# A change to a kernel

A Trainium2 kernel in raw Bass. Each change is traced through the code before it is run; then its result is given, and at the end why.

## The inputs

From the reference program:

~~~python
D_MODEL = 1024
BATCH = 1
SEQ = 1024
DEPTH = 2
N_EVEN = (DEPTH + 1) // 2
N_ODD = DEPTH // 2
POOL_WIDTH = D_MODEL // 2
POOL_WINDOWS = (2, 4, 8, 16)
POOL_GROUPS = len(POOL_WINDOWS)
POOL_GROUP_DIM = POOL_WIDTH // POOL_GROUPS
DIFF_WIDTH = D_MODEL // 2
DIFF_HEAD_DIM = 64
DIFF_HEADS = DIFF_WIDTH // (2 * DIFF_HEAD_DIM)
EVEN_INNER = POOL_WIDTH + DIFF_WIDTH
EVEN_IN_COLS = POOL_WIDTH + 3 * DIFF_WIDTH + EVEN_INNER
EVEN_SPLITS = (POOL_WIDTH, POOL_WIDTH + DIFF_WIDTH, POOL_WIDTH + 2 * DIFF_WIDTH, POOL_WIDTH + 3 * DIFF_WIDTH)
ATTN_BLOCK = 128
RET_HEADS = 8
RET_KEY_DIM = D_MODEL // RET_HEADS
RET_VAL_DIM = D_MODEL // RET_HEADS
RET_QK = RET_HEADS * RET_KEY_DIM
RET_INNER = RET_HEADS * RET_VAL_DIM
RET_IN_COLS = 2 * RET_QK + 2 * RET_INNER
RET_SPLITS = (RET_QK, 2 * RET_QK, 2 * RET_QK + RET_INNER)
RET_CHUNK = 128
EPS = 1e-6
kernel_name = "hybrid_pool_diffattn_retention_gated"
_drawn_inputs = setup_inputs
def setup_inputs(seed: int = 0) -> dict:
    key = jax.random.key(seed)
    ks = jax.random.split(key, 24)
    f32 = jnp.float32
    nrm = lambda k, shape, scale: jax.random.normal(k, shape, f32) * scale
    E, O = N_EVEN, N_ODD
    return {
        "x": jax.random.normal(ks[0], (BATCH, SEQ, D_MODEL), f32),
        "even_ln": 1.0 + nrm(ks[1], (E, D_MODEL), 0.05),
        "even_w_in": nrm(ks[2], (E, D_MODEL, EVEN_IN_COLS), D_MODEL ** -0.5),
        "even_pool_w": nrm(ks[3], (E, POOL_GROUPS, POOL_GROUP_DIM, POOL_GROUP_DIM), POOL_GROUP_DIM ** -0.5),
        "even_pool_scale": 1.0 + nrm(ks[4], (E, POOL_WIDTH), 0.1),
        "even_q_gain": 1.0 + nrm(ks[5], (E, DIFF_HEAD_DIM), 0.05),
        "even_k_gain": 1.0 + nrm(ks[6], (E, DIFF_HEAD_DIM), 0.05),
        "even_lam_q1": nrm(ks[7], (E, DIFF_HEAD_DIM), 0.1),
        "even_lam_k1": nrm(ks[8], (E, DIFF_HEAD_DIM), 0.1),
        "even_lam_q2": nrm(ks[9], (E, DIFF_HEAD_DIM), 0.1),
        "even_lam_k2": nrm(ks[10], (E, DIFF_HEAD_DIM), 0.1),
        "even_head_gain": 1.0 + nrm(ks[11], (E, 2 * DIFF_HEAD_DIM), 0.05),
        "even_w_out": nrm(ks[12], (E, EVEN_INNER, D_MODEL), EVEN_INNER ** -0.5),
        "odd_ln": 1.0 + nrm(ks[13], (O, D_MODEL), 0.05),
        "odd_w_in": nrm(ks[14], (O, D_MODEL, RET_IN_COLS), D_MODEL ** -0.5),
        "odd_norm_g": 1.0 + nrm(ks[15], (O, RET_INNER), 0.05),
        "odd_norm_b": nrm(ks[16], (O, RET_INNER), 0.02),
        "odd_w_out": nrm(ks[17], (O, RET_INNER, D_MODEL), RET_INNER ** -0.5),
    }
def setup_inputs(seed=0):
    import zlib
    import numpy as np
    out = dict(_drawn_inputs(seed))
    spreads = {}
    factors = {'even_q_gain': 3.042,
     'even_k_gain': 2.947,
     'even_lam_k1': 33.104,
     'even_lam_q2': 8.0,
     'even_lam_k2': 31.451,
     'even_head_gain': 2.743,
     'odd_norm_b': 6.076,
     'even_lam_q1': 8.0,
     'odd_norm_g': 2.935}
    for name, (base, spread) in spreads.items():
        noise = np.random.default_rng([zlib.crc32(name.encode()), seed]).standard_normal(out[name].shape)
        drawn = base * np.exp(spread * noise) if base else spread * noise
        out[name] = __import__('jax').numpy.asarray(drawn.astype(out[name].dtype))
    for name, factor in factors.items():
        out[name] = (out[name] * factor).astype(out[name].dtype)
    return out
~~~

## The kernel

This version passes the check below. Parts that the changes do not touch are left out, as marked.

~~~python
import concourse.bass as bass
from concourse import mybir
from contextlib import ExitStack
import math
D = 1024
SEQ = 1024
P = 128
KT = D // P
NB = SEQ // P
HALF = 512
AH = 4
PG = 4
RH = 8
EPS = 1e-6
LAM_INIT = 0.8 - 0.6 * math.exp(0.0)
NEG = -1e30
OUT0 = 4 * AH + 2 * PG
IN1 = OUT0 + D // P
OUT1 = IN1 + 4 * RH
TILES = OUT1 + D // P
PHASE_TILE = (0, OUT0, IN1, OUT1)
K_ORDER = ([*range(KT)], [4, 5, 6, 7, 3, 2, 1, 0], [*range(KT)], [*range(KT)])
COLS = dict(g0=(0, 8), g1=(8, 8), pool_scale=(16, 4), q_gain=(20, 1), k_gain=(21, 1), head_gain=(22, 1),
            norm_g=(23, 8), norm_b=(31, 8), lam=(39, 256))
N_COLS = 295
CONST = dict(ident=(0, 128), causal=(128, 128), zeta=(256, 8), xi=(264, 8), decay=(272, 8),
             undecay=(280, 8), maps=(288, 2), ones=(290, 1), inv_count=(291, 64))
N_CONST = 355
Z_LAG = 3
def retention_tile(h, b):
    if h < Z_LAG:
        return 2 * IN1 + 6 * h + b - 2 if b >= 2 else None
    if h < RH:
        return 2 * IN1 + 6 * Z_LAG + 8 * (h - Z_LAG) + b
    return 2 * IN1 + 6 * Z_LAG + 8 * (RH - Z_LAG) + b if b < 2 * Z_LAG else None
def score_parts(b):
    keys = P * (b + 1)
    return [(c, min(HALF, keys - c)) for c in range(0, keys, HALF)]
def turn_parts(b):
    return [(k, min(4, b + 1 - k)) for k in range(0, b + 1, 4)]
def block_before(a, b, lag):
    n = NB * a + b - lag
    return (n // NB, n % NB) if 0 <= n < AH * NB else None
def numbered(keys):
    keys = list(keys)
    assert len(set(keys)) == len(keys)
    return {k: i + 1 for i, k in enumerate(keys)}
SCORES = numbered(("score", a, b, m, i) for a in range(AH) for b in range(NB) for m in range(2)
                  for i in range(len(score_parts(b))))
BLOCKS = numbered((a, b) for a in range(AH) for b in range(NB))
def turn_steps():
    for h in range(AH + 1):
        for b in range(NB):
            if h == 0 and b == 2:
                yield ("stat", 0)
            if h == 0 and b == 3:
                yield from [("rms", 0, 0), ("rms", 0, 1)]
            if b == 2 and h >= 2:
                yield from [("headout", h - 2, 0), ("headout", h - 2, 1)]
            if h < AH:
                if b == 4:
                    yield ("qstat", h)
                if b == 5:
                    yield ("kstat", h)
                if b == 6:
                    yield from [("qnorm", h, 0), ("qnorm", h, 1)]
                if b == 7:
                    yield from [("knorm", h, 0), ("knorm", h, 1), ("v", h, 0), ("v", h, 1)]
            if block_before(h - 1, b, 1):
                a1, b1 = block_before(h - 1, b, 1)
                for i in range(len(turn_parts(b1))):
                    yield ("probs", a1, b1, i)
    for j in range(2 * PG + 1):
        if j == 0:
            for i in range(len(turn_parts(NB - 1))):
                yield ("probs", AH - 1, NB - 1, i)
        if j == 2:
            yield from [("headout", AH - 1, 0), ("headout", AH - 1, 1)]
        if j == 2 * PG or (j >= 3 and j % 2):
            i = PG - 1 if j == 2 * PG else (j - 3) // 2
            yield from [("pool", i, 0), ("pool", i, 1)]
    for h in range(RH + 1):
        for b in range(NB):
            if h == 0 and b == 4:
                yield ("stat", 1)
            if h == 0 and b == 5:
                yield from [("rms", 1, 0), ("rms", 1, 1)]
            if b == 5 and h >= 1:
                yield from [("ry", h - 1, 0), ("ry", h - 1, 1)]
            if b == 6 and h < RH:
                yield from [("rk", h, 0), ("rk", h, 1)]
            if b == 7 and h < RH:
                yield from [("rv", h, 0), ("rv", h, 1)]
TURN = numbered(turn_steps())
POWERS = numbered(
# ... lines 96 to 99 left out
WIDE = numbered([("stat", 0)] + [(c, h) for h in range(AH) for c in "qk"] + [("stat", 1)])
GATES = numbered([("head", a) for a in range(AH)] + [("pool",)] + [("ret", a) for a in range(RH)])
RET_STEPS = ("scores0", "scores1", "add0", "add1", "out0", "out1")
def ret_step(a, name):
    return len(RET_STEPS) * a + RET_STEPS.index(name) + 1
def build_trunk(nc, xT, w_stream, cols_in, const_in, dist_in, pool_w_in, x1T, outT):
    fp32, f32r = mybir.dt.float32, mybir.dt.float32r
    ACT, ALU, AX = mybir.ActivationFunctionType, mybir.AluOpType, mybir.AxisListType
    with ExitStack() as ctx:
        def sb(name, shape, dt=fp32):
            return ctx.enter_context(nc.sbuf_tensor(name, shape, dt))
        def sem(name):
            return ctx.enter_context(nc.semaphore(name))
# ... lines 113 to 120 left out
        pool_w = sb("pool_w", [P, PG, P])
        rms = sb("rms", [P, SEQ])
        rms_col = sb("rms_col", [P, NB])
        rms_sq = sb("rms_sq", [P, NB])
        squares = sb("squares", [P, SEQ])
        square_ring = sb("square_ring", [P, 2, HALF])
        wide = sb("wide", [P, NB, P])
        qT = sb("qT", [P, 2, SEQ])
        kT = sb("kT", [P, 2, SEQ])
        vT = sb("vT", [P, SEQ])
        v = sb("v", [P, 2, NB, P])
        alibi = sb("alibi", [P, SEQ])
        probs = sb("probs", [P, 2, 2, SEQ])
        probsT = sb("probsT", [P, NB, P])
        head_out = sb("head_out", [P, NB, P])
        head_norm = sb("head_norm", [P, NB, P])
        junk_act = sb("junk_act", [P, P])
# ... lines 138 to 157 left out
        def col(name, i=0, n=1):
            at, _ = COLS[name]
            return cols[:, at + i:at + i + n]
        def con(name, i=0, n=1):
            at, _ = CONST[name]
            return const[:, at + i:at + i + n]
        ident, causal = con("ident", 0, P), con("causal", 0, P)
        def chunks(ap):
            return ap.rearrange("p (n d) -> p n d", n=NB)
        r_qT, r_kT, r_v = qT[:, 0, :], kT[:, 0, :], v[:, 0]
        k_hat, r_state = chunks(probs[:, 0, 0, :]), chunks(probs[:, 0, 1, :])
        masked, y = chunks(probs[:, 1, 0, :]), chunks(probs[:, 1, 1, :])
        z_now = head_norm[:, :, :].rearrange("p n d -> p (n d)")
        z_last = head_out[:, :, :].rearrange("p n d -> p (n d)")
        residual = probs[:, 1].rearrange("p m (i s) -> p (m i) s", s=HALF)
        u_raw, window_sum = qT[:, 0, :], (kT[:, 0, :], v[:, 0].rearrange("p n d -> p (n d)"))
        bank = [ctx.enter_context(nc.psum_tensor(f"bank{i}", [P, HALF], fp32)) for i in range(8)]
        ps_proj, ps_turn, ps_score, ps_out = bank[0:2], bank[2:4], bank[4:7], bank[7]
        ps_ret = dict(scores0=bank[4], scores1=bank[5], add0=bank[6], add1=bank[7], out0=bank[4], out1=bank[5])
        s_cols = sem("s_cols")
        s_small = sem("s_small")
        s_x = [[sem(f"s_x{k}_{f}") for f in range(2)] for k in range(KT)]
# ... lines 180 to 189 left out
        s_proj = sem("s_proj")
        s_placed = [sem(f"s_placed{f}") for f in range(2)]
        s_turn = sem("s_turn")
# ... lines 193 to 196 left out
        s_wide = sem("s_wide")
# ... lines 198 to 207 left out
        s_comb = sem("s_comb")
        s_av = sem("s_av")
        s_kept = sem("s_kept")
        s_hnorm = sem("s_hnorm")
        s_pool = sem("s_pool")
# ... lines 213 to 215 left out
        s_y = sem("s_y")
        s_mix = sem("s_mix")
        def z_buffer(h, b):
            return z_last if b in (2, 3) else z_now
        def placed(t, f):
            return s_placed[f], t + 1
        def turned(key):
            n = TURN[key] - 1
            return s_turned[n % 2], n // 2 + 1
        def ready(phase, k, f):
            if phase == 0:
                return s_x[k][f], 16
            if phase == 1:
                return turned(("headout", k - PG, f) if k >= PG else ("pool", PG - 1 - k, f))
            if phase == 2:
                return placed(OUT0 + k, f)
            return s_mix, 2 * k + f + 1
        def half(f):
            return slice(f * HALF, (f + 1) * HALF)
        def tok(n):
            return slice(n * P, (n + 1) * P)
        block = ctx.enter_context(nc.Block())
        @block.sync
        def _(sp):
            xT_v = xT.rearrange("(k p) s -> p k s", p=P)
            x1_v = x1T.rearrange("(k p) s -> p k s", p=P)
            out_v = outT.rearrange("(k p) s -> p k s", p=P)
            def load_weights(t):
                if t >= 2:
                    sp.wait_ge(s_wlo, t - 1)
                sp.dma_start(w_raw[:, t % 2], w_stream[t]).then_inc(s_raw[t % 2], 16)
            load_weights(0)
            for f in range(2):
                for k in range(KT):
                    sp.dma_start(state[:, k, half(f)], xT_v[:, k, half(f)]).then_inc(s_x[k][f], 16)
            load_weights(1)
            for t in range(2, TILES + 4):
                if t < TILES:
                    load_weights(t)
                for layer, first, source in ((0, OUT0, xT_v), (1, OUT1, x1_v)):
                    d = t - 2 - first
                    if 0 <= d < KT:
                        if layer and d == 0:
                            sp.wait_ge(s_x1, 16 * 2 * KT)
                        for f in range(2):
                            slot = 2 * (d % 2) + f
                            if d >= 2:
                                sp.wait_ge(*placed(first + d - 2, f))
                            else:
                                sp.wait_ge(s_turn, TURN[("ry", RH - 1, 1) if layer else ("probs", AH - 1, NB - 1, 1)])
                            sp.dma_start(residual[:, slot, :], source[:, d, half(f)]).then_inc(s_res[slot], 16)
                    e = d - 2
                    if 0 <= e < KT:
                        for f in range(2):
                            sp.wait_ge(*placed(first + e, f))
                            if layer:
                                sp.dma_start(out_v[:, e, half(f)], state[:, e, half(f)]).then_inc(s_out, 16)
                            else:
                                sp.dma_start(x1_v[:, e, half(f)], state[:, e, half(f)]).then_inc(s_x1, 16)
            sp.wait_ge(s_out, 16 * 2 * KT)
        @block.gpsimd
        def _(pool):
            nc.gpsimd.memset(minus_half[:], -0.5).then_inc(s_half, 1)
            pool.wait_ge(s_half, 1)
            def argument(key):
                if key[0] in ("head", "group"):
                    return s_powin, key[1] + 1 + (AH if key[0] == "group" else 0)
                return turned(key if key[0] == "stat" else (key[0] + "stat", key[1]))
            for key, i in POWERS.items():
                n = 16 if key[0] in ("q", "k") else NB
                pool.wait_ge(*argument(key))
                nc.gpsimd.tensor_tensor(pow_out[:, i % 2, 0:n], pow_in[:, 0:n], minus_half[:, 0:n],
                                        ALU.pow).then_inc(s_pow, 1)
        @block.tensor
        def _(pe):
            def project(n):
                t, f = n // 2, n % 2
                if f == 0:
                    pe.wait_ge(s_whi, t + 1)
                    pe.wait_ge(s_wlo, t + 1)
                if t >= 1:
                    pe.wait_ge(*placed(t - 1, f))
                phase = sum(t >= first for first in PHASE_TILE) - 1
                for i, k in enumerate(K_ORDER[phase]):
                    if t in PHASE_TILE:
                        pe.wait_ge(s_xlo, 2 * KT * phase + KT * f + i + 1)
                    nc.tensor.matmul(ps_proj[f][:], w_hi[:, t % 2, k], x_hi[:, k, half(f)], start=(i == 0), stop=False)
                    nc.tensor.matmul(ps_proj[f][:], w_hi[:, t % 2, k], x_lo[:, k, half(f)], start=False, stop=False)
                    last = nc.tensor.matmul(ps_proj[f][:], w_lo[:, t % 2, k], x_hi[:, k, half(f)],
                                            start=False, stop=(i == KT - 1))
                last.then_inc(s_proj, 1)
            def turn_bank(key):
                n = TURN[key] - 1
                if n >= 2:
                    pe.wait_ge(s_turned[n % 2], n // 2)
                return ps_turn[n % 2]
            def turn4(key, source):
                into = turn_bank(key)
                for i in range(4):
                    last = nc.tensor.transpose(into[:, tok(i)], source(i), ident)
                last.then_inc(s_turn, 1)
            def turn_wide(name, *rest, column):
                pe.wait_ge(s_wide, WIDE[column])
                for f in range(2):
                    turn4((name, *rest, f), lambda i: wide[:, 4 * f + i, :])
            def token_stats(layer):
                pe.wait_ge(s_acc, 2 * KT * (layer + 1))
                into = turn_bank(("stat", layer))
                for n in range(NB):
                    last = nc.tensor.matmul(into[:, n:n + 1], squares[:, tok(n)], con("ones"), start=True, stop=True)
                last.then_inc(s_turn, 1)
            def head_stats(name, h, squared):
                pe.wait_ge(s_sqh, squared)
                into = turn_bank((name, h))
                for n in range(NB):
                    last = nc.tensor.matmul(into[:, 2 * n:2 * n + 2], squares[:, tok(n)], con("maps", 0, 2),
                                            start=True, stop=True)
                last.then_inc(s_turn, 1)
            def scores(a, b):
                if b == 0:
                    pe.wait_ge(*turned(("knorm", a, 1)))
                for m in range(2):
                    rows = slice(64 * m, 64 * m + 64)
                    for i, (c, n) in enumerate(score_parts(b)):
                        step = SCORES["score", a, b, m, i]
                        if step > 3:
                            pe.wait_ge(s_biased, step - 3)
                        nc.tensor.matmul(ps_score[(step - 1) % 3][:, 0:n], qT[rows, a % 2, tok(b)],
                                         kT[rows, a % 2, c:c + n], start=True, stop=True).then_inc(s_score, 1)
            def turn_probs(a, b):
                pe.wait_ge(s_comb, BLOCKS[a, b])
                for i, (k0, n) in enumerate(turn_parts(b)):
                    into = turn_bank(("probs", a, b, i))
                    for j in range(n):
                        last = nc.tensor.transpose(into[:, tok(j)], probs[:, b % 2, 0, tok(k0 + j)], ident)
                    last.then_inc(s_turn, 1)
            def values(a, b):
                pe.wait_ge(*turned(("probs", a, b, len(turn_parts(b)) - 1)))
                if BLOCKS[a, b] > 1:
                    pe.wait_ge(s_kept, BLOCKS[a, b] - 1)
                for k in range(b + 1):
                    last = nc.tensor.matmul(ps_out[:, 0:P], probsT[:, k, :], v[:, a % 2, k, :],
                                            start=(k == 0), stop=(k == b))
                last.then_inc(s_av, 1)
            def turn_head_output(a):
                pe.wait_ge(s_hnorm, a + 1)
                for f in range(2):
                    turn4(("headout", a, f), lambda i: head_norm[:, 4 * f + i, :])
            for h in range(AH + 1):
                for b in range(NB):
                    if h == 0 and b == 2:
                        pe.wait_ge(s_small, 48)
                    if h >= 1 and b:
                        scores(h - 1, b)
                    if block_before(h - 1, b, 2):
                        values(*block_before(h - 1, b, 2))
                    if h >= 1 and not b:
                        scores(h - 1, b)
                    project(8 * h + b)
                    if h == 0 and b == 2:
                        token_stats(0)
                    if h == 0 and b == 3:
                        turn_wide("rms", 0, column=("stat", 0))
                    if h >= 2 and b == 2:
                        turn_head_output(h - 2)
                    if h < AH and b == 4:
                        head_stats("qstat", h, 2 * h + 1)
                    if h < AH and b == 5:
                        head_stats("kstat", h, 2 * h + 2)
                    if h < AH and b == 6:
                        turn_wide("qnorm", h, column=("q", h))
                    if h < AH and b == 7:
                        turn_wide("knorm", h, column=("k", h))
                        pe.wait_ge(*placed(4 * h + 2, 1))
                        for f in range(2):
                            turn4(("v", h, f), lambda i: vT[:, tok(4 * f + i)])
                    if block_before(h - 1, b, 1):
                        turn_probs(*block_before(h - 1, b, 1))
            for j in range(2 * PG + 1):
                if j < 2:
                    values(AH - 1, NB - 2 + j)
                if j < 2 * PG:
                    project(8 * (AH + 1) + j)
                if j == 0:
                    turn_probs(AH - 1, NB - 1)
                if j == 2:
                    turn_head_output(AH - 1)
                if j == 2 * PG or (j >= 3 and j % 2):
                    i = PG - 1 if j == 2 * PG else (j - 3) // 2
                    pe.wait_ge(s_pool, i + 1)
                    for f in range(2):
                        nc.tensor.matmul(turn_bank(("pool", i, f))[:], pool_w[:, PG - 1 - i, :],
                                         probs[:, 0, i % 2, half(f)], start=True, stop=True).then_inc(s_turn, 1)
            for n in range(2 * OUT0, 2 * IN1):
                project(n)
            for h in range(RH + 1):
                a = h - 1
                for b in range(NB):
                    if h >= 1 and b == 0:
                        pe.wait_ge(*placed(retention_tile(a, 7) // 2, 1))
                        if a >= 1:
                            pe.wait_ge(s_y, a)
                        for g in range(2):
                            for n in range(4 * g, 4 * g + 4):
                                last = nc.tensor.matmul(ps_ret[f"scores{g}"][:, tok(n % 4)], r_kT[:, tok(n)],
                                                        r_qT[:, tok(n)], start=True, stop=True)
                            last.then_inc(s_ret, 1)
                        pe.wait_ge(*turned(("rk", a, 1)))
                        pe.wait_ge(*turned(("rv", a, 1)))
                        for g in range(2):
                            if a >= 1:
                                pe.wait_ge(s_state, 2 * (a - 1) + g + 1)
                            for n in range(4 * g, min(4 * g + 4, NB - 1)):
                                last = nc.tensor.matmul(ps_ret[f"add{g}"][:, tok(n % 4)], k_hat[:, n, :],
                                                        r_v[:, n, :], start=True, stop=True)
                            last.then_inc(s_ret, 1)
                    if h >= 1 and b == 2:
                        for g in range(2):
                            pe.wait_ge(s_mask, 2 * a + g + 1)
                            pe.wait_ge(s_state, 2 * a + g + 1)
                            for n in range(4 * g, 4 * g + 4):
                                into = ps_ret[f"out{g}"][:, tok(n % 4)]
                                last = nc.tensor.matmul(into, masked[:, n, :], r_v[:, n, :], start=True, stop=(n == 0))
                                if n:
                                    last = nc.tensor.matmul(into, r_qT[:, tok(n)], r_state[:, n - 1, :],
                                                            start=False, stop=True)
                            last.then_inc(s_ret, 1)
                    if h >= 1 and b == 5 and h == RH:
                        pe.wait_ge(s_y, h)
                        for f in range(2):
                            turn4(("ry", a, f), lambda i: y[:, 4 * f + i, :])
                    n = retention_tile(h, b)
                    if n is not None:
                        project(n)
                    if h == 0 and b == 4:
                        token_stats(1)
                    if h == 0 and b == 5:
                        turn_wide("rms", 1, column=("stat", 1))
                    if h >= 1 and b == 5 and h < RH:
                        pe.wait_ge(s_y, h)
                        for f in range(2):
                            turn4(("ry", a, f), lambda i: y[:, 4 * f + i, :])
                    if h < RH and b == 6:
                        pe.wait_ge(*placed(retention_tile(h, 3) // 2, 1))
                        for f in range(2):
                            turn4(("rk", h, f), lambda i: r_kT[:, tok(4 * f + i)])
                    if h < RH and b == 7:
                        pe.wait_ge(*placed(retention_tile(h, 5) // 2, 1))
                        for f in range(2):
                            turn4(("rv", h, f), lambda i: vT[:, tok(4 * f + i)])
            for n in range(2 * OUT1, 2 * TILES):
                project(n)
        @block.scalar
        def _(act):
            act.dma_start(cols[:], cols_in).then_inc(s_cols, 16)
            for into, source in ((const, const_in), (alibi, dist_in), (pool_w, pool_w_in)):
                act.dma_start(into[:], source).then_inc(s_small, 16)
            def weights_hi(t):
                if t < TILES:
                    act.wait_ge(s_raw[t % 2], 16 * (t // 2 + 1))
                    if t >= 2:
                        act.wait_ge(s_proj, 2 * (t - 1))
                    nc.scalar.copy(w_hi[:, t % 2], w_raw[:, t % 2]).then_inc(s_whi, 1)
            def split_hi(phase):
                if phase:
                    act.wait_ge(s_proj, 2 * PHASE_TILE[phase])
                for f in range(2):
                    for k in K_ORDER[phase]:
# ... lines 484 to 487 left out
                        else:
                            nc.scalar.copy(x_hi[:, k, half(f)], state[:, k, half(f)]).then_inc(s_xhi, 1)
            def token_squares(layer):
                for f in range(2):
                    for k in range(KT):
                        act.wait_ge(*ready(2 * layer, k, f))
                        n = KT * 2 * layer + KT * f + k
                        if n >= 2:
                            act.wait_ge(s_acc, n - 1)
                        nc.scalar.activation(square_ring[:, n % 2, :], state[:, k, half(f)],
                                             ACT.Square).then_inc(s_sq, 1)
            def from_turn(key, n):
                act.wait_ge(s_turn, TURN[key])
                return ps_turn[(TURN[key] - 1) % 2][:, 0:n]
            def copy_turned(key, out):
                nc.scalar.copy(out, from_turn(key, out.free_size())).then_inc(turned(key)[0], 1)
            def copy_probs(a, b):
                if BLOCKS[a, b] > 1:
                    act.wait_ge(s_av, BLOCKS[a, b] - 1)
                for i, (k0, n) in enumerate(turn_parts(b)):
                    copy_turned(("probs", a, b, i), probsT[:, k0:k0 + n, :])
            def keep_values(a, b):
                act.wait_ge(s_av, BLOCKS[a, b])
                if b == 0:
                    if a >= 1:
                        act.wait_ge(s_hnorm, a)
                act.wait_ge(s_kept, BLOCKS[a, b] - 1) if BLOCKS[a, b] > 1 else None
                nc.scalar.activation(junk_act[:], ps_out[:, 0:P], ACT.Square, accum_out=head_sq[:, a % 2, b:b + 1])
                nc.scalar.copy(head_out[:, b, :], ps_out[:, 0:P]).then_inc(s_kept, 1)
            act.wait_ge(s_cols, 16)
            weights_hi(0)
            split_hi(0)
            for h in range(AH + 1):
                a = h - 1
                for b in range(NB):
                    if h >= 1 and b == 0:
                        act.wait_ge(*placed(4 * a + 3, 1))
                        nc.scalar.activation(state[:, PG + a, :], state[:, PG + a, :], ACT.Silu).then_inc(s_gate, 1)
                    if h >= 1:
                        act.wait_ge(s_max, BLOCKS[a, b])
                        for m in range(2):
                            here = probs[:, b % 2, m, 0:P * (b + 1)]
                            last = nc.scalar.activation(
                                here, here, ACT.Exp, bias=neg_max[:, b % 2, m:m + 1],
                                accum_out=row_sum1[:, b % 2:b % 2 + 1] if m else row_sum0[:, a % 2, b:b + 1])
                        last.then_inc(s_exp, 1)
                        if block_before(a, b, 2):
                            keep_values(*block_before(a, b, 2))
# ... lines 536 to 545 left out
                    if h < AH and b in (3, 4):
                        if h:
                            act.wait_ge(*placed(4 * h + b - 3, 1))
                        else:
                            act.wait_ge(s_first, b - 2)
                        act.wait_ge(s_turn, TURN[("qstat", h) if b == 4 else ("kstat", h - 1) if h else ("stat", 0)])
                        nc.scalar.activation(squares[:], (kT if b == 4 else qT)[:, h % 2, :],
                                             ACT.Square).then_inc(s_sqh, 1)
                    if h < AH and b == 7:
                        if h >= 2:
                            act.wait_ge(s_av, BLOCKS[h - 2, NB - 1])
                        for f in range(2):
                            copy_turned(("v", h, f), v[:, h % 2, 4 * f:4 * f + 4, :])
                    if block_before(a, b, 1):
                        copy_probs(*block_before(a, b, 1))
            keep_values(AH - 1, NB - 2)
            weights_hi(OUT0 - PG + 1)
            copy_probs(AH - 1, NB - 1)
            keep_values(AH - 1, NB - 1)
            act.wait_ge(*placed(OUT0 - PG - 1, 1))
            nc.scalar.activation(state[:, 0:PG, :], state[:, 0:PG, :], ACT.Silu).then_inc(s_gate, 1)
            for t in range(OUT0 - PG + 1, IN1):
# ... lines 568 to 571 left out
            for h in range(RH + 1):
                a = h - 1
                for b in range(NB):
# ... lines 575 to 577 left out
                    if h >= Z_LAG and b == 2 or h == RH and b in (4, 6):
                        act.wait_ge(*placed(retention_tile(h, b - 1) // 2, 1))
                        z = z_buffer(h, b - 2)
                        nc.scalar.activation(z, z, ACT.Silu).then_inc(s_gate, 1)
                    if h < RH and b >= 2:
                        f = n % 2
                        act.wait_ge(s_proj, n + 1)
                        if h >= 1:
                            if b == 2:
                                act.wait_ge(s_ret, ret_step(a, "scores1"))
                                act.wait_ge(s_turn, TURN["rk", a, 1])
                            if b == 4:
                                act.wait_ge(s_turn, TURN["rv", a, 1])
                            if b == 6:
                                act.wait_ge(s_ret, ret_step(a, "out1"))
                        into = (r_kT, vT, r_qT)[b // 2 - 1]
                        nc.scalar.copy(into[:, half(f)], ps_proj[f][:]).then_inc(s_placed[f], 1)
                    if h == 0 and b == 3:
                        token_squares(1)
                    if h >= 1 and b == 5:
                        if a == 0:
                            act.wait_ge(s_x1, 16 * 2 * KT)
                            act.wait_ge(s_xlo, 3 * 2 * KT)
                        for f in range(2):
                            key = ("ry", a, f)
                            nc.scalar.activation(state[:, a, half(f)], from_turn(key, HALF), ACT.Identity,
                                                 scale=col("norm_g", a), bias=col("norm_b", a)).then_inc(turned(key)[0], 1)
                    if h == 0 and b == 5:
                        for f in range(2):
# ... lines 607 to 617 left out
        def _(dve):
            links = [0]
            def link(ins):
                links[0] += 1
                ins.then_inc(s_link, 1)
                dve.wait_ge(s_link, links[0])
            def weights_lo(t):
                if t < TILES:
                    dve.wait_ge(s_whi, t + 1)
                    nc.vector.tensor_tensor(w_lo[:, t % 2], w_raw[:, t % 2], w_hi[:, t % 2].bitcast(fp32),
                                            ALU.subtract).then_inc(s_wlo, 1)
            def split_lo(phase):
                for f in range(2):
                    for i, k in enumerate(K_ORDER[phase]):
                        dve.wait_ge(s_xhi, 2 * KT * phase + KT * f + i + 1)
                        x, hi, lo = state[:, k, half(f)], x_hi[:, k, half(f)].bitcast(fp32), x_lo[:, k, half(f)]
                        if phase in (0, 2):
# ... lines 635 to 649 left out
            def from_turn(key, n=HALF):
                dve.wait_ge(s_turn, TURN[key])
                return ps_turn[(TURN[key] - 1) % 2][:, 0:n]
            def pow_of(key, n):
                dve.wait_ge(s_pow, POWERS[key])
                return pow_out[:, POWERS[key] % 2, 0:n]
            def pow_slot(key, n):
                if POWERS[key] > 1:
                    dve.wait_ge(s_pow, POWERS[key] - 1)
                return pow_in[:, 0:n]
            def times_rms(n, out):
                dve.wait_ge(s_proj, n + 1)
                nc.vector.tensor_tensor(out, ps_proj[n % 2][:], rms[:, half(n % 2)], ALU.mult).then_inc(s_placed[n % 2], 1)
            def token_stats(layer):
                key = ("stat", layer)
                nc.vector.tensor_scalar(pow_slot(key, NB), from_turn(key, NB), 1.0 / D, EPS, ALU.mult,
                                        ALU.add).then_inc(turned(key)[0], 1)
                r = pow_of(key, NB)
                nc.vector.tensor_copy(rms_col[:], r)
                nc.vector.tensor_tensor(rms_sq[:], r, r, ALU.mult)
                if layer:
                    dve.wait_ge(s_turn, TURN["knorm", AH - 1, 1])
                nc.vector.tensor_copy(wide[:], r.unsqueeze(2).to_broadcast([P, NB, P])).then_inc(s_wide, 1)
            def head_stats(name, key):
                nc.vector.tensor_scalar(pow_slot(key, 16), from_turn(name, 16), 1.0 / 64, EPS, ALU.mult,
                                        ALU.add).then_inc(turned(name)[0], 1)
            def head_wide(key, used):
                dve.wait_ge(s_turn, TURN[used])
                nc.vector.tensor_copy(wide[:].rearrange("p n (m c) -> p (n m) c", m=2),
                                      pow_of(key, 16).unsqueeze(2).to_broadcast([P, 16, 64])).then_inc(s_wide, 1)
            def normalise(name, h, x, gain):
                for f in range(2):
                    key = (name, h, f)
                    here = x[:, h % 2, half(f)]
                    nc.vector.scalar_tensor_tensor(here, here, gain, from_turn(key), ALU.mult,
                                                   ALU.mult).then_inc(turned(key)[0], 1)
# ... lines 686 to 708 left out
            def combine(a, b):
                dve.wait_ge(s_exp, BLOCKS[a, b])
                s = b % 2
                link(nc.vector.reciprocal(ratio[:, s, 0:1], row_sum1[:, s:s + 1]))
                link(nc.vector.scalar_tensor_tensor(ratio[:, s, 1:2], row_sum0[:, a % 2, b:b + 1], ratio[:, s, 0:1],
                                                    neg_lam[:], ALU.mult, ALU.mult))
                keys = P * (b + 1)
                nc.vector.scalar_tensor_tensor(probs[:, s, 0, 0:keys], probs[:, s, 1, 0:keys], ratio[:, s, 1:2],
                                               probs[:, s, 0, 0:keys], ALU.mult, ALU.add).then_inc(s_comb, 1)
            def head_power(a):
                dve.wait_ge(s_kept, BLOCKS[a, NB - 1])
                total = row_sum0[:, a % 2, :]
                link(nc.vector.scalar_tensor_tensor(tiny[:, 0:NB], total, EPS, total, ALU.mult, ALU.mult))
                nc.vector.scalar_tensor_tensor(pow_slot(("head", a), NB), head_sq[:, a % 2, :], 1.0 / P, tiny[:, 0:NB],
                                               ALU.mult, ALU.add).then_inc(s_powin, 1)
            def head_normalise(a):
                f = pow_of(("head", a), NB)
                if a:
                    dve.wait_ge(s_turn, TURN["headout", a - 1, 1])
                nc.vector.tensor_tensor(head_norm[:], head_out[:], f.unsqueeze(2).to_broadcast([P, NB, P]),
                                        ALU.mult).then_inc(s_hnorm, 1)
            def head_gate(a):
                dve.wait_ge(s_gate, GATES["head", a])
                for f in range(2):
                    key, gate = ("headout", a, f), state[:, PG + a, half(f)]
                    nc.vector.scalar_tensor_tensor(gate, from_turn(key), head_gain[:], gate, ALU.mult,
                                                   ALU.mult).then_inc(turned(key)[0], 1)
# ... lines 736 to 752 left out
            def pool_gate(i):
                dve.wait_ge(s_gate, GATES[("pool",)])
                g = PG - 1 - i
                for f in range(2):
                    key, gate = ("pool", i, f), state[:, g, half(f)]
                    nc.vector.scalar_tensor_tensor(gate, from_turn(key), col("pool_scale", g), gate, ALU.mult,
                                                   ALU.mult).then_inc(turned(key)[0], 1)
            def add_residual(n, layer):
                t, f = n // 2, n % 2
                d = t - (OUT1 if layer else OUT0)
                slot = 2 * (d % 2) + f
                dve.wait_ge(s_proj, n + 1)
                dve.wait_ge(s_res[slot], 16 * (4 * layer + d // 2 + 1))
                nc.vector.tensor_tensor(state[:, d, half(f)], ps_proj[f][:], residual[:, slot, :],
                                        ALU.add).then_inc(s_placed[f], 1)
# ... lines 768 to 937 left out
    def put(name, value):
        at, n = CONST[name]
        const[:, at:at + n] = value
# ... lines 941 to 953 left out
def kernel(x, even_ln, even_w_in, even_pool_w, even_pool_scale, even_q_gain, even_k_gain,
# ... lines 955 to 959 left out
    def column_tiles(w, starts):
        w4 = np.asarray(w[0]).reshape(KT, P, -1)
        return [np.ascontiguousarray(w4[:, :, c:c + P].transpose(1, 0, 2)) for c in starts]
    pool, diff = PG * P, AH * P
    q0, k0, v0, z0 = pool, pool + diff, pool + 2 * diff, pool + 3 * diff
# ... lines 965 to 975 left out
    def by_partition(a):
        return np.asarray(a[0]).reshape(-1, P).T
# ... lines 978 to 985 left out
        pool_w=np.ascontiguousarray(np.asarray(even_pool_w[0]).transpose(1, 0, 2)))
    nc = bacc.Bacc("TRN2", target_bir_lowering=False, num_devices=1)
    fp32 = mybir.dt.float32
    args = [nc.dram_tensor(f"in_{name}", a.shape, fp32, kind="ExternalInput").ap() for name, a in arrays.items()]
    x1T = nc.dram_tensor("x1T_dram", (D, SEQ), fp32, kind="Internal").ap()
    outT = nc.dram_tensor("outT_dram", (D, SEQ), fp32, kind="ExternalOutput").ap()
# ... lines 992 to 995 left out
~~~

## The check

Each version is built for the chip and then run in the instruction-level simulator with its race detector on. The run must end, and the outputs must be finite and agree with the reference within bounds. A version can fail by a data race, a semaphore race, a deadlock, NaN or inf, wrong values, a read of memory that it has not written, or a refusal by the build. The simulator fills memory that was never written with NaN and refuses most reads of bytes that still belong to an earlier tile.

## Change 1, to the kernel above

~~~diff
--- before.py
+++ after.py
@@ -1,6 +1,7 @@
 import concourse.bass as bass
 from concourse import mybir
 from contextlib import ExitStack
+from functools import partial
 import math
 D = 1024
 SEQ = 1024
@@ -51,10 +52,16 @@
 def turn_steps():
     for h in range(AH + 1):
         for b in range(NB):
+            if block_before(h - 1, b, 1):
+                a1, b1 = block_before(h - 1, b, 1)
+                for i in range(len(turn_parts(b1))):
+                    yield ("probs", a1, b1, i)
             if h == 0 and b == 2:
                 yield ("stat", 0)
             if h == 0 and b == 3:
                 yield from [("rms", 0, 0), ("rms", 0, 1)]
+            if h >= 1 and b == 1:
+                yield from [("v", h - 1, 0), ("v", h - 1, 1)]
             if b == 2 and h >= 2:
                 yield from [("headout", h - 2, 0), ("headout", h - 2, 1)]
             if h < AH:
@@ -65,11 +72,7 @@
                 if b == 6:
                     yield from [("qnorm", h, 0), ("qnorm", h, 1)]
                 if b == 7:
-                    yield from [("knorm", h, 0), ("knorm", h, 1), ("v", h, 0), ("v", h, 1)]
-            if block_before(h - 1, b, 1):
-                a1, b1 = block_before(h - 1, b, 1)
-                for i in range(len(turn_parts(b1))):
-                    yield ("probs", a1, b1, i)
+                    yield from [("knorm", h, 0), ("knorm", h, 1)]
     for j in range(2 * PG + 1):
         if j == 0:
             for i in range(len(turn_parts(NB - 1))):
@@ -128,7 +131,7 @@
         qT = sb("qT", [P, 2, SEQ])
         kT = sb("kT", [P, 2, SEQ])
         vT = sb("vT", [P, SEQ])
-        v = sb("v", [P, 2, NB, P])
+        v = sb("v", [P, NB, P])
         alibi = sb("alibi", [P, SEQ])
         probs = sb("probs", [P, 2, 2, SEQ])
         probsT = sb("probsT", [P, NB, P])
@@ -164,13 +167,13 @@
         ident, causal = con("ident", 0, P), con("causal", 0, P)
         def chunks(ap):
             return ap.rearrange("p (n d) -> p n d", n=NB)
-        r_qT, r_kT, r_v = qT[:, 0, :], kT[:, 0, :], v[:, 0]
+        r_qT, r_kT, r_v = qT[:, 0, :], kT[:, 0, :], v
         k_hat, r_state = chunks(probs[:, 0, 0, :]), chunks(probs[:, 0, 1, :])
         masked, y = chunks(probs[:, 1, 0, :]), chunks(probs[:, 1, 1, :])
         z_now = head_norm[:, :, :].rearrange("p n d -> p (n d)")
         z_last = head_out[:, :, :].rearrange("p n d -> p (n d)")
         residual = probs[:, 1].rearrange("p m (i s) -> p (m i) s", s=HALF)
-        u_raw, window_sum = qT[:, 0, :], (kT[:, 0, :], v[:, 0].rearrange("p n d -> p (n d)"))
+        u_raw, window_sum = qT[:, 0, :], (kT[:, 0, :], qT[:, 1, :])
         bank = [ctx.enter_context(nc.psum_tensor(f"bank{i}", [P, HALF], fp32)) for i in range(8)]
         ps_proj, ps_turn, ps_score, ps_out = bank[0:2], bank[2:4], bank[4:7], bank[7]
         ps_ret = dict(scores0=bank[4], scores1=bank[5], add0=bank[6], add1=bank[7], out0=bank[4], out1=bank[5])
@@ -288,7 +291,7 @@
                                         ALU.pow).then_inc(s_pow, 1)
         @block.tensor
         def _(pe):
-            def project(n):
+            def project(n, *steps):
                 t, f = n // 2, n % 2
                 if f == 0:
                     pe.wait_ge(s_whi, t + 1)
@@ -303,21 +306,27 @@
                     nc.tensor.matmul(ps_proj[f][:], w_hi[:, t % 2, k], x_lo[:, k, half(f)], start=False, stop=False)
                     last = nc.tensor.matmul(ps_proj[f][:], w_lo[:, t % 2, k], x_hi[:, k, half(f)],
                                             start=False, stop=(i == KT - 1))
-                last.then_inc(s_proj, 1)
+                    if i == KT - 1:
+                        last.then_inc(s_proj, 1)
+                    for j, step in enumerate(steps):
+                        if i == (j + 1) * KT // len(steps) - 1:
+                            step()
             def turn_bank(key):
                 n = TURN[key] - 1
                 if n >= 2:
                     pe.wait_ge(s_turned[n % 2], n // 2)
                 return ps_turn[n % 2]
-            def turn4(key, source):
+            def turn4(key, source, *after):
+                if after:
+                    pe.wait_ge(*after)
                 into = turn_bank(key)
                 for i in range(4):
                     last = nc.tensor.transpose(into[:, tok(i)], source(i), ident)
                 last.then_inc(s_turn, 1)
+            def both_halves(name, *rest, source, after):
+                return [partial(turn4, (name, *rest, f), lambda i, f=f: source(4 * f + i), *after) for f in range(2)]
             def turn_wide(name, *rest, column):
-                pe.wait_ge(s_wide, WIDE[column])
-                for f in range(2):
-                    turn4((name, *rest, f), lambda i: wide[:, 4 * f + i, :])
+                return both_halves(name, *rest, source=lambda i: wide[:, i, :], after=(s_wide, WIDE[column]))
             def token_stats(layer):
                 pe.wait_ge(s_acc, 2 * KT * (layer + 1))
                 into = turn_bank(("stat", layer))
@@ -342,25 +351,28 @@
                             pe.wait_ge(s_biased, step - 3)
                         nc.tensor.matmul(ps_score[(step - 1) % 3][:, 0:n], qT[rows, a % 2, tok(b)],
                                          kT[rows, a % 2, c:c + n], start=True, stop=True).then_inc(s_score, 1)
+            def turn_probs_part(a, b, i, k0, n):
+                pe.wait_ge(s_comb, BLOCKS[a, b])
+                into = turn_bank(("probs", a, b, i))
+                for j in range(n):
+                    last = nc.tensor.transpose(into[:, tok(j)], probs[:, b % 2, 0, tok(k0 + j)], ident)
+                last.then_inc(s_turn, 1)
             def turn_probs(a, b):
-                pe.wait_ge(s_comb, BLOCKS[a, b])
-                for i, (k0, n) in enumerate(turn_parts(b)):
-                    into = turn_bank(("probs", a, b, i))
-                    for j in range(n):
-                        last = nc.tensor.transpose(into[:, tok(j)], probs[:, b % 2, 0, tok(k0 + j)], ident)
-                    last.then_inc(s_turn, 1)
+                return [partial(turn_probs_part, a, b, i, k0, n) for i, (k0, n) in enumerate(turn_parts(b))]
             def values(a, b):
                 pe.wait_ge(*turned(("probs", a, b, len(turn_parts(b)) - 1)))
                 if BLOCKS[a, b] > 1:
                     pe.wait_ge(s_kept, BLOCKS[a, b] - 1)
                 for k in range(b + 1):
-                    last = nc.tensor.matmul(ps_out[:, 0:P], probsT[:, k, :], v[:, a % 2, k, :],
+                    last = nc.tensor.matmul(ps_out[:, 0:P], probsT[:, k, :], v[:, k, :],
                                             start=(k == 0), stop=(k == b))
                 last.then_inc(s_av, 1)
             def turn_head_output(a):
-                pe.wait_ge(s_hnorm, a + 1)
-                for f in range(2):
-                    turn4(("headout", a, f), lambda i: head_norm[:, 4 * f + i, :])
+                return both_halves("headout", a, source=lambda i: head_norm[:, i, :], after=(s_hnorm, a + 1))
+            def pool_product(i, f):
+                pe.wait_ge(s_pool, i + 1)
+                nc.tensor.matmul(turn_bank(("pool", i, f))[:], pool_w[:, PG - 1 - i, :],
+                                 probs[:, 0, i % 2, half(f)], start=True, stop=True).then_inc(s_turn, 1)
             for h in range(AH + 1):
                 for b in range(NB):
                     if h == 0 and b == 2:
@@ -371,41 +383,42 @@
                         values(*block_before(h - 1, b, 2))
                     if h >= 1 and not b:
                         scores(h - 1, b)
-                    project(8 * h + b)
+                    steps = []
+                    if block_before(h - 1, b, 1):
+                        steps += turn_probs(*block_before(h - 1, b, 1))
                     if h == 0 and b == 2:
-                        token_stats(0)
+                        steps += [partial(token_stats, 0)]
                     if h == 0 and b == 3:
-                        turn_wide("rms", 0, column=("stat", 0))
+                        steps += turn_wide("rms", 0, column=("stat", 0))
+                    if h >= 1 and b == 1:
+                        steps += both_halves("v", h - 1, source=lambda i: vT[:, tok(i)], after=placed(4 * h - 2, 1))
                     if h >= 2 and b == 2:
-                        turn_head_output(h - 2)
+                        steps += turn_head_output(h - 2)
                     if h < AH and b == 4:
-                        head_stats("qstat", h, 2 * h + 1)
+                        steps += [partial(head_stats, "qstat", h, 2 * h + 1)]
                     if h < AH and b == 5:
-                        head_stats("kstat", h, 2 * h + 2)
+                        steps += [partial(head_stats, "kstat", h, 2 * h + 2)]
                     if h < AH and b == 6:
-                        turn_wide("qnorm", h, column=("q", h))
+                        steps += turn_wide("qnorm", h, column=("q", h))
                     if h < AH and b == 7:
-                        turn_wide("knorm", h, column=("k", h))
-                        pe.wait_ge(*placed(4 * h + 2, 1))
-                        for f in range(2):
-                            turn4(("v", h, f), lambda i: vT[:, tok(4 * f + i)])
-                    if block_before(h - 1, b, 1):
-                        turn_probs(*block_before(h - 1, b, 1))
+                        steps += turn_wide("knorm", h, column=("k", h))
+                    project(8 * h + b, *steps)
             for j in range(2 * PG + 1):
                 if j < 2:
                     values(AH - 1, NB - 2 + j)
-                if j < 2 * PG:
-                    project(8 * (AH + 1) + j)
+                steps = []
                 if j == 0:
-                    turn_probs(AH - 1, NB - 1)
+                    steps += turn_probs(AH - 1, NB - 1)
                 if j == 2:
-                    turn_head_output(AH - 1)
+                    steps += turn_head_output(AH - 1)
                 if j == 2 * PG or (j >= 3 and j % 2):
                     i = PG - 1 if j == 2 * PG else (j - 3) // 2
-                    pe.wait_ge(s_pool, i + 1)
-                    for f in range(2):
-                        nc.tensor.matmul(turn_bank(("pool", i, f))[:], pool_w[:, PG - 1 - i, :],
-                                         probs[:, 0, i % 2, half(f)], start=True, stop=True).then_inc(s_turn, 1)
+                    steps += [partial(pool_product, i, f) for f in range(2)]
+                if j < 2 * PG:
+                    project(8 * (AH + 1) + j, *steps)
+                else:
+                    for step in steps:
+                        step()
             for n in range(2 * OUT0, 2 * IN1):
                 project(n)
             for h in range(RH + 1):
@@ -440,29 +453,22 @@
                                     last = nc.tensor.matmul(into, r_qT[:, tok(n)], r_state[:, n - 1, :],
                                                             start=False, stop=True)
                             last.then_inc(s_ret, 1)
-                    if h >= 1 and b == 5 and h == RH:
-                        pe.wait_ge(s_y, h)
-                        for f in range(2):
-                            turn4(("ry", a, f), lambda i: y[:, 4 * f + i, :])
+                    steps = []
+                    if h == 0 and b == 4:
+                        steps += [partial(token_stats, 1)]
+                    if h == 0 and b == 5:
+                        steps += turn_wide("rms", 1, column=("stat", 1))
+                    if h >= 1 and b == 5:
+                        steps += both_halves("ry", a, source=lambda i: y[:, i, :], after=(s_y, h))
+                    if h < RH and b == 6:
+                        steps += both_halves("rk", h, source=lambda i: r_kT[:, tok(i)],
+                                             after=placed(retention_tile(h, 3) // 2, 1))
+                    if h < RH and b == 7:
+                        steps += both_halves("rv", h, source=lambda i: vT[:, tok(i)],
+                                             after=placed(retention_tile(h, 5) // 2, 1))
                     n = retention_tile(h, b)
                     if n is not None:
-                        project(n)
-                    if h == 0 and b == 4:
-                        token_stats(1)
-                    if h == 0 and b == 5:
-                        turn_wide("rms", 1, column=("stat", 1))
-                    if h >= 1 and b == 5 and h < RH:
-                        pe.wait_ge(s_y, h)
-                        for f in range(2):
-                            turn4(("ry", a, f), lambda i: y[:, 4 * f + i, :])
-                    if h < RH and b == 6:
-                        pe.wait_ge(*placed(retention_tile(h, 3) // 2, 1))
-                        for f in range(2):
-                            turn4(("rk", h, f), lambda i: r_kT[:, tok(4 * f + i)])
-                    if h < RH and b == 7:
-                        pe.wait_ge(*placed(retention_tile(h, 5) // 2, 1))
-                        for f in range(2):
-                            turn4(("rv", h, f), lambda i: vT[:, tok(4 * f + i)])
+                        project(n, *steps)
             for n in range(2 * OUT1, 2 * TILES):
                 project(n)
         @block.scalar
@@ -551,13 +557,13 @@
                         act.wait_ge(s_turn, TURN[("qstat", h) if b == 4 else ("kstat", h - 1) if h else ("stat", 0)])
                         nc.scalar.activation(squares[:], (kT if b == 4 else qT)[:, h % 2, :],
                                              ACT.Square).then_inc(s_sqh, 1)
-                    if h < AH and b == 7:
+                    if block_before(a, b, 1):
+                        copy_probs(*block_before(a, b, 1))
+                    if h >= 1 and b == 1:
                         if h >= 2:
                             act.wait_ge(s_av, BLOCKS[h - 2, NB - 1])
                         for f in range(2):
-                            copy_turned(("v", h, f), v[:, h % 2, 4 * f:4 * f + 4, :])
-                    if block_before(a, b, 1):
-                        copy_probs(*block_before(a, b, 1))
+                            copy_turned(("v", a, f), v[:, 4 * f:4 * f + 4, :])
             keep_values(AH - 1, NB - 2)
             weights_hi(OUT0 - PG + 1)
             copy_probs(AH - 1, NB - 1)
~~~

### Trace

1. The diff, in order.
- `partial` is imported.
- `turn_steps`: `probs` keys move to the front of each `(h, b)`. `("v", h, f)` leaves b = 7 of head h and becomes `("v", h - 1, f)` at b = 1 of the next trip. This renumbers `TURN`, and so the banks `ps_turn[n % 2]` and the counts of `s_turned`.
- `v` shrinks from `[P, 2, NB, P]` to `[P, NB, P]`. `r_v` becomes `v`, and the second `window_sum` buffer becomes `qT[:, 1, :]`.
- `project(n, *steps)` issues turning steps between its k groups.
- `turn4` gains `after`. `both_halves`, `turn_wide`, `turn_probs`, `turn_head_output` and `pool_product` return or serve as deferred steps.
- `values` reads `v[:, k, :]`.
- The tensor engine's three loops build step lists. The last-head `ry` turn moves into `project`.
- The scalar engine copies `probs` first, then at `h >= 1 and b == 1` copies `("v", a, f)` into `v`.

2. Do the step positions work? Step j runs at `i == (j + 1) * KT // len(steps) - 1`. One step gives i = 7, two give 3 and 7, three give 1, 4 and 7, four give 1, 3, 5 and 7. Every step runs once, and `s_proj` is incremented at i = 7 before the final step. The turn matmuls go to banks 2 and 3, the projection group stays in bank 0 or 1. A `start=True` in the turn bank clears bits only in its own bank (the Trainium skill, PSUM page), so the open projection group survives.

3. Does the order of `TURN` match the issue order? At (1, 1) the generator gives probs(0,0,0), v(0,0), v(0,1), and the step list is the same. At (2, 2) it gives probs(1,1,0), then the two headout keys, again the same. At (1, 7) it gives two probs parts of block 6, then two knorm keys. Pool, `ry`, `rk` and `rv` keep their order. The numbering is consistent.

4. Is `vT` overwritten before its later turn? Tile 4h + 2 is projected at b = 4 and 5. The turn of v(h-1) is issued in `project(8h + 1)`, ahead of `project(8h + 4)` on the same queue. Matmuls complete in program order (the Trainium skill, TensorE page), so any writer waiting for that `s_proj` count is after the turn. The turn itself waits for `placed(4 * h - 2, 1)`, which is tile 4(h-1) + 2. The f = 0 half is placed earlier by the same engine. This closes.

5. Is `qT[:, 1, :]` free for the pool windows? Its last matmul readers are `scores(3, b)`, b up to 7, all issued before `project(40)`. The raw pool tiles are 20 to 23: the gate tiles end at 19, by `placed(OUT0 - PG - 1, 1)`. `pool_group` is left out; if it begins from the pool projection, `s_proj` 41 comes after those scores. Nothing printed contradicts this.

6. Can the single `v` be overwritten too early? At h = 2, b = 1 the scalar engine writes v for a = 1 after `act.wait_ge(s_av, BLOCKS[h - 2, NB - 1])`, which is count 8. The tensor engine issues values(0, 7) at (2, 1), since n = 8 + 1 - 2 = 7, before `project(17)` and its v steps. The write-after-read side is ordered and does not block.

7. Is the new `v` ready when `values` reads it? Take h = 1, a = 0. With k the zero-based turn index of probs(0,0,0), v(0,0) is k + 1 and v(0,1) is k + 2.
- Scalar engine at (1, 1): `copy_probs(0, 0)` releases turn k, and only then `copy_turned(("v", a, f), v[:, 4 * f:4 * f + 4, :])` writes `v`, releasing k + 1 and k + 2.
- Tensor engine at (1, 1): turn k, turn v0, turn v1. The turn of v1 waits in `turn_bank` for `s_turned[k % 2]` at (k + 2) // 2, which is only the release of turn k.
- Tensor engine at (1, 2): `scores(0, 2)`, then `values(0, 0)`, whose matmul reads `v[:, 0, :]`.

8. What does `values(0, 0)` wait for? `pe.wait_ge(*turned(("probs", a, b, len(turn_parts(b)) - 1)))` is `s_turned[k % 2]` at k // 2 + 1, met by the probs copy alone. The copy of v0 increments the other parity, and it follows the probs copy in the scalar queue. `s_kept` is skipped because `BLOCKS[0, 0]` is 1. Before the change, the v copies at b = 7 of the previous trip preceded this probs copy on the same engine, so the same wait covered them. The swap removes that cover.

9. Does another wait close it indirectly? `scores(0, 2)` uses steps 5 and 6, waiting for `s_biased` 2 and 3. Those belong to blocks 0 and 1. `biased_scores` is left out, but the exp that block 1 feeds is issued on the scalar engine before the v copies, so a vector-side wait on `s_exp` up to block 1 gives nothing. An `s_exp` for block 2 would need `s_max` of block 2, whose scores come in this very trip. `project(10)`, with its `s_whi` wait, is issued after `values`. The next step to wait for v0's release is probs(0, 1), turn k + 3, inside `project(10)`, again after the read. So the scalar write of `v[:, 0:4, :]` and the matmul read of `v[:, 0, :]` are unordered.

10. Does it repeat, and how far? For a = 1 at (3 - 1, 2), `values(1, 0)` also waits for `s_kept` 8. That is `keep_values(0, 7)`, issued at (2, 1) before the v copies, so it does not help. `values(a, 1)` at b = 3 is covered, since probs(a, 1) waited for v0's release. v1 is released before later turns, well ahead of `values(a, 4)` at b = 6. Only block 0 of each of the four heads is exposed.

11. Do the interleaved steps hang? At (h, 4) the scalar engine waits for `TURN["qstat", h]` before copying probs(a, 3). The qstat turn waits for `s_sqh`, raised by the scalar engine at b = 3, and for the turn two earlier, released at b = 3 or before, so it proceeds. At (h, 5), kstat needs the first part of probs(a, 4), copied by the scalar engine after an exp and a keep whose scores and values precede the projection. At (8, 5), `ry` moves from before `project(127)` into it; f = 0 at i = 3 waits for `s_y` 8, which the old order already obtained before `s_proj` 128. For h < 8 the DVE lines are left out; the last head suggests no dependence on that projection. No cycle appears.

12. Is anything refused or out of bounds? `r_v` as the whole tensor is indexed with three dimensions in the printed uses, and `window_sum` keeps `[P, SEQ]`. Memory falls. The retention `r_v` is first written long after `values(3, 7)`, behind an `rv` turn on the tensor queue.

13. Weighing: the missing order between the scalar copy of v(a, 0) and `values(a, 0)` exists on every schedule and is first met at a = 0. By timing the copy may well land before the matmul, since about three k groups and two scores lie between, so stale or NaN data is only possible. The race detector needs only the missing order. The forecast is a data race on `v`.

Verdict before the run: it fails with a data race (chance of passing: 5 in 100).

### Result

The version failed with a data race.

~~~text
RaceCondition: Single-core race (core 0)
WRITE(v) without proper synchronization with prior op READ(v) which is PE instruction #304, but this WRITE is only synchronized with PE instructions through #288.
Prior Instruction I-755 :  PE Matmult wait:S[s_turned1]>=5 out=[dt.float32@bank7_set:[[512, 128], [1, 128]]] in=[dt.float32@v_set:[[1024, 128], [1, 128]], dt.float32@probsT_set:[[1024, 128], [1, 128]]] start_tensor_calc=True stop_tensor_calc=True tile_size=(128, 128) tile_position=(0, 0)  update:S[s_av]++1
Current Instruction I-5904 : ACT TensorCopy wait:S[s_turn]>=11 out=[dt.float32@v_set:[[1024, 128], [1, 512]]] in=[dt.float32@bank2_set:[[512, 128], [1, 512]]]  update:S[s_turned0]++1
~~~

## Trying a fix

Steps 7 to 9 found it. `values(0, 0)` waits for `s_turned1` at 5, the release of probs, turn 10. The ACT copy into `v` waits for `s_turn` 11, turn v0, and releases `s_turned0`. The repair must make block 0's values wait for the v copies.

~~~diff
--- before.py
+++ after.py
@@ -362,4 +362,6 @@
             def values(a, b):
                 pe.wait_ge(*turned(("probs", a, b, len(turn_parts(b)) - 1)))
+                if b == 0:
+                    pe.wait_ge(*turned(("v", a, 1)))
                 if BLOCKS[a, b] > 1:
                     pe.wait_ge(s_kept, BLOCKS[a, b] - 1)
~~~

Turn v1 is number 12 for head 0, so the new wait is `s_turned1` at 6; the scalar engine copies v0 first, so both halves are covered, for every head. Both turns are issued in the preceding `project`, and the copies need only values already issued, so no cycle appears in printed lines. The next increment of that parity follows the wait. What remains is a left-out vector or scalar line that clashes with the interleaved steps or `window_sum`. Chance of passing: 86 in 100.

The patched version passed the check.

The patched version passed the check, though it was not run on a chip. The run confirms that the one wait cures the race and that it closes no cycle, which also answers the forecast's doubt about left-out lines. The wait is slightly wider than the fault: block 0 reads only `v[:, 0, :]`, yet it also waits for the copy of the second half. The single `v`, the later turns and the interleaved steps stay. No other place to mend shows.

## Why change 1 failed

The deciding rule is read from the code: a semaphore count covers work finished before its increment, and nothing that the same engine does afterwards. Before the change, the v copies at b = 7 came ahead of the probs copy of block 0 on the scalar queue, so the one wait in `values` covered both. The Trainium skill's overview page calls unsynced concurrent access a real hazard, so a chip could multiply stale `v` (not run).

The trace in hindsight. The forecast was right, and by the real cause. Steps 7 and 8 decided it, and both hold. Recounted: steps 5 and 6 of `SCORES` wait for `s_biased` 2 and 3, probs(0,1) is the first later turn to wait for the release of v(0,0), and `project(127)` is the last head's b = 5. Steps 5, 9 and 11 leaned partly on left-out lines (`pool_group`, `biased_scores`, the vector side of `ry`). Since the patched version passes with only one wait added, the check finds no hang and no fault in the `qT[:, 1, :]` window buffer. The trace named no second fault.

To carry over. When a copy is moved behind another on one engine, check every consumer that waited only for the second copy: that wait no longer covers the moved copy. Unless another wait on the consumer's side covers it, as the wait in `turn_bank` does for `values(a, 1)`, the consumer has to be ordered after the moved copy, here by one more wait.
